# A change to a kernel

A Trainium2 kernel in Tile. Each change is traced through the code before it is run; then its result is given, and at the end why.

## The inputs

From the reference program:

~~~python
D_MODEL = 1024
BATCH = 1
SEQ = 256
DEPTH = 2
CTX_LEN = 256
GRID_W = 64
HEAD_DIM = 64
ROPE_THETA = 10000.0
EPS = 1e-6
Q_BLOCK = 128
N_BRANCH = 4
BRANCH_WIDTH = 256
A_HEADS = 4
A_KV_HEADS = 2
B_HEADS = 4
B_Q_RANK = 256
B_KV_RANK = 128
B_NOPE = 64
B_ROPE = 32
B_V = 64
C_HEADS = 4
C_KV_HEADS = 2
WINDOW = 128
WIN_BLOCK = 128
POOL_WINDOWS = (2, 4, 8, 16)
POOL_GROUPS = 4
POOL_DIM = 64
D_FF = ((8 * D_MODEL + 3 * 256 - 1) // (3 * 256)) * 256
IN_SPLITS = (A_HEADS * HEAD_DIM, A_KV_HEADS * HEAD_DIM, A_KV_HEADS * HEAD_DIM,
             B_Q_RANK, B_KV_RANK, B_ROPE,
             C_HEADS * HEAD_DIM, C_KV_HEADS * HEAD_DIM, C_KV_HEADS * HEAD_DIM,
             POOL_GROUPS * POOL_DIM, N_BRANCH * D_MODEL)
D_IN = sum(IN_SPLITS)
kernel_name = 'hybrid_prefix_diffusion_block'
_drawn_inputs = setup_inputs
def setup_inputs(seed: int = 0) -> dict:
    key = jax.random.key(seed)
    ks = iter(jax.random.split(key, 32))
    f32 = jnp.float32
    L = DEPTH
    def nrm(shape, fan_in):
        return jax.random.normal(next(ks), shape, f32) * fan_in ** -0.5
    def gain(shape, noise=0.02):
        return 1.0 + noise * jax.random.normal(next(ks), shape, f32)
    return {
        'x': jax.random.normal(next(ks), (BATCH, SEQ, D_MODEL), f32),
        'c': jax.random.normal(next(ks), (BATCH, D_MODEL), f32),
        'ctx': jax.random.normal(next(ks), (BATCH, CTX_LEN, D_MODEL), f32),
        'c_ctx': jax.random.normal(next(ks), (D_MODEL,), f32),
        'ada_w': nrm((L, D_MODEL, 6 * D_MODEL), D_MODEL),
        'ada_b': 0.02 * jax.random.normal(next(ks), (L, 6 * D_MODEL), f32),
        'mix_pre_g': gain((L, D_MODEL)),
        'mix_post_g': gain((L, D_MODEL)),
        'ffn_pre_g': gain((L, D_MODEL)),
        'ffn_post_g': gain((L, D_MODEL)),
        'w_in': nrm((L, D_MODEL, D_IN), D_MODEL),
        'a_qn_g': gain((L, HEAD_DIM)),
        'a_kn_g': gain((L, HEAD_DIM)),
        'b_qa_g': gain((L, B_Q_RANK)),
        'b_kva_g': gain((L, B_KV_RANK)),
        'b_w_qb': nrm((L, B_Q_RANK, B_HEADS * (B_NOPE + B_ROPE)), B_Q_RANK),
        'b_w_kvb': nrm((L, B_KV_RANK, B_HEADS * (B_NOPE + B_V)), B_KV_RANK),
        'c_sink': jax.random.normal(next(ks), (L, C_HEADS), f32),
        'd_w_pool': nrm((L, POOL_GROUPS, POOL_DIM, POOL_DIM), POOL_DIM),
        'd_scale': gain((L, POOL_GROUPS * POOL_DIM), 0.1),
        'w_branch': nrm((L, N_BRANCH, BRANCH_WIDTH, D_MODEL), BRANCH_WIDTH),
        'w_out': nrm((L, D_MODEL, D_MODEL), D_MODEL),
        'w_ffn1': nrm((L, D_MODEL, D_FF), D_MODEL),
        'w_ffn3': nrm((L, D_MODEL, D_FF), D_MODEL),
        'w_ffn2': nrm((L, D_FF, D_MODEL), D_FF),
    }
def setup_inputs(seed=0):
    import zlib
    import numpy as np
    out = dict(_drawn_inputs(seed))
    spreads = {}
    factors = {'mix_pre_g': 3.89,
     'mix_post_g': 3.946,
     'ffn_pre_g': 3.545,
     'ffn_post_g': 4.506,
     'a_qn_g': 8.0,
     'a_kn_g': 8.0,
     'b_qa_g': 8.0,
     'b_kva_g': 8.0,
     'c_sink': 8.0}
    for name, (base, spread) in spreads.items():
        noise = np.random.default_rng([zlib.crc32(name.encode()), seed]).standard_normal(out[name].shape)
        drawn = base * np.exp(spread * noise) if base else spread * noise
        out[name] = jnp.asarray(drawn.astype(out[name].dtype))
    for name, factor in factors.items():
        out[name] = (out[name] * factor).astype(out[name].dtype)
    return out
~~~

## The kernel

This version passes the check below. Parts that the changes do not touch are left out, as marked.

~~~python
from contextlib import ExitStack
import numpy as np
import concourse.bass as bass
import concourse.tile as tile
from concourse import mybir
F = mybir.dt.float32
R = mybir.dt.float32r
BF = mybir.dt.bfloat16
AF = mybir.ActivationFunctionType
ALU = mybir.AluOpType
AX = mybir.AxisListType
D = 1024
NK = 8
LAYERS = 2
D_FF = 2816
NF = D_FF // 128
# ... lines 17 to 22 stand in the diff
    row, col = (t // 64).astype(np.float32), (t % 64).astype(np.float32)
    def rope(rot):
        n = rot // 4
        inv = np.float32(10000.0) ** (-np.arange(n, dtype=np.float32) / np.float32(n))
        ang = np.concatenate([row[:, None] * inv, col[:, None] * inv], axis=-1).astype(np.float32)
        c, s = np.cos(ang).astype(np.float32), np.sin(ang).astype(np.float32)
        return np.concatenate([c, c, -s, s], axis=-1)
    def tok(a):
        return np.ascontiguousarray(a.reshape(2, 128, -1).transpose(1, 0, 2))
    r64, r32 = tok(rope(64)), tok(rope(32))
    pool = np.zeros((4, 256, 256), np.float32)
    for g, w in enumerate((2, 4, 8, 16)):
# ... lines 35 to 40 left out
    mask = np.zeros((128, 2, 128), np.float32)
    mask[:, 0][i[None, :] > i[:, None]] = NEG
    mask[:, 1][i[None, :] < i[:, None]] = NEG
    return {"rope64": r64, "rope32": r32, "pool": pool, "mask": mask, "ident": np.eye(128, dtype=np.float32)}
class Backbone:
    def __init__(self, tc, ctx, d):
        self.tc, self.nc, self.d = tc, tc.nc, d
        p = lambda name, bufs=1, **k: ctx.enter_context(tc.tile_pool(name=name, bufs=bufs, **k))
        self.const = p("const")
        self.wp = p("w")
        self.hp = p("h")
        self.mp = p("m")
        self.ap_ = p("ada")
        self.small = p("small", 5)
        self.psg = p("psg", 4, space=bass.MemoryType.PSUM)
        self.psa = p("psa", 4, space=bass.MemoryType.PSUM)
    def act(self, out, in_, func=AF.Copy, **k):
        return self.nc.scalar.activation(out, in_, func, **k)
    def tt(self, out, a, b, op):
        return self.nc.vector.tensor_tensor(out=out, in0=a, in1=b, op=op)
    def ts(self, out, a, s1, s2=None, op0=ALU.mult, op1=ALU.add):
        if s2 is None:
            return self.nc.vector.tensor_scalar(out=out, in0=a, scalar1=s1, scalar2=None, op0=op0)
        return self.nc.vector.tensor_scalar(out=out, in0=a, scalar1=s1, scalar2=s2, op0=op0, op1=op1)
    def stt(self, out, a, s, b, op0, op1):
        return self.nc.vector.scalar_tensor_tensor(out=out, in0=a, scalar=s, in1=b, op0=op0, op1=op1)
    def split(self, h, l, src, scale=None):
        if scale is None:
            self.act(h, src)
            self.tt(l, src, h.bitcast(F), ALU.subtract)
        else:
            self.act(h, src, scale=scale)
            self.stt(l, src, scale, h.bitcast(F), ALU.mult, ALU.subtract)
    def sm(self, n, tag):
        return self.small.tile([128, n], F, tag=tag, name=tag)
# ... lines 76 to 81 left out
    def wload(self, src, nk, n):
        raw = self.wp.tile([128, 1024], F, tag="raw", name="raw", bufs=3)
# ... lines 84 to 86 left out
        for k0 in range(0, nk, step):
            m = min(step, nk - k0)
            h = self.wp.tile([128, 512], R, tag="wh", name="wh", bufs=WB)
            l = self.wp.tile([128, 512], R, tag="wl", name="wl", bufs=WB)
            self.split(h[:, 0:m * n], l[:, 0:m * n], rv[:, k0:k0 + m].rearrange("p k n -> p (k n)"))
            out += [(h[:, i * n:(i + 1) * n], l[:, i * n:(i + 1) * n]) for i in range(m)]
        return out
    def wunit(self, w, c0, n, k0=0, nk=NK):
        v = w.rearrange("(k p) n -> p k n", p=128)
        out = []
        for k in range(k0, k0 + nk, 4):
            m = min(4, k0 + nk - k)
            out += self.wload(v[:, k:k + m, c0:c0 + n], m, n)
        return out
    def gemm(self, jobs, nk):
        for k in range(nk):
            for ps, lhs, rhs, opens in jobs:
                (ah, al), (bh, bl) = lhs[k], rhs[k]
                mm, last = self.nc.tensor.matmul, k == nk - 1
                mm(ps, ah, bh, start=k == 0 and opens, stop=False, skip_group_check=True)
                mm(ps, ah, bl, start=False, stop=False, skip_group_check=True)
                mm(ps, al, bh, start=False, stop=last, skip_group_check=True)
    def gemm1(self, ps, lhs, rhs):
        self.gemm([(ps, lhs, rhs, True)], len(lhs))
    def tr(self, out, in_):
        k = in_.shape[0]
        self.nc.tensor.transpose(out, in_, self.ident[0:k, 0:k])
    def pg(self):
        return self.psg.tile([128, 512], F, tag="g", name="g")
    def pa(self):
        return self.psa.tile([128, 512], F, tag="a", name="a")
    def setup(self):
        nc, d, c = self.nc, self.d, self.const
        t = lambda shape, name, dt=F: c.tile(shape, dt, name=name, tag=name)
        self.ident = t([128, 128], "ident")
        nc.sync.dma_start(self.ident, d["ident"])
# ... lines 123 to 129 stand in the diff
        self.mhalf = t([128, 8], "mhalf")
        nc.vector.memset(self.mhalf, -0.5)
        ps = self.pa()
        self.tr(ps[:, 0:16], cin)
        th, u = t([128, 16], "silu_t"), t([128, 16], "silu_u")
        self.cs = t([128, 2, 8], "cs")
        self.act(th, ps[:, 0:16], AF.Tanh, scale=0.5)
        self.stt(u, th, 1.0, ps[:, 0:16], ALU.add, ALU.mult)
        self.ts(self.cs.rearrange("p a b -> p (a b)"), u, 0.5)
    def setup2(self):
        nc, d, c = self.nc, self.d, self.const
        t = lambda shape, name, dt=F: c.tile(shape, dt, name=name, tag=name)
        g = nc.gpsimd.dma_start
        self.cols = []
        for l in range(LAYERS):
# ... lines 145 to 154 left out
            ps = self.pa()
            self.tr(ps[:, 0:85], vin)
            col = t([128, 85], f"cols{l}")
            self.act(col, ps[:, 0:85])
            self.cols.append(dict(mix=col[:, 0:8], ffn=col[:, 8:16], ada=col[:, 16:64], ds=col[:, 64:66],
# ... lines 160 to 165 left out
        self.mask, self.identb = t([128, 2, 128], "mask", BF), t([128, 128], "identb", BF)
        nc.vector.tensor_copy(self.mask, mf)
        nc.vector.tensor_copy(self.identb, self.ident)
    def layer_consts(self, l):
# ... lines 170 to 172 left out
        gk = t([128, 2, 64], "gk")
        g(gk[:, 0], d["a_qn_g"][l].partition_broadcast(128))
        g(gk[:, 1], d["a_kn_g"][l].partition_broadcast(128))
        self.gk = gk
        self.rg = t([128, 2, 2, 128], "rg")
        for tt in range(2):
            self.tt(self.rg[:, tt, :, 0:64], gk, self.r64[:, tt:tt + 1, 0:64].to_broadcast([128, 2, 64]), ALU.mult)
            for a, b in ((0, 32), (32, 0)):
                self.tt(self.rg[:, tt, :, 64 + a:96 + a], gk[:, :, b:b + 32],
                        self.r64[:, tt:tt + 1, 64 + a:96 + a].to_broadcast([128, 2, 32]), ALU.mult)
        self.sink, self.nsink = t([128, 4], "sink"), t([128, 4], "nsink")
        g(self.sink, d["c_sink"][l].partition_broadcast(128))
        self.ts(self.nsink, self.sink, -1.0)
        wpl = t([128, 2, 128], "wpl")
# ... lines 187 to 190 left out
        self.wpl = wpl
    def ada_first(self):
        w = self.d["ada_w"][0].rearrange("(k p) n -> p k n", p=128)
        ps = [self.pg() for _ in range(4)]
        for k in range(NK):
            for j in range(2):
                raw = self.wp.tile([128, 1024], F, tag="raw", name="raw", bufs=3)
                self.nc.sync.dma_start(raw, w[:, k, j * D:(j + 1) * D])
                for h in range(2):
                    self.nc.tensor.matmul(ps[2 * j + h][0:2], self.cs[:, :, k], raw[:, h * 512:(h + 1) * 512],
                                          start=k == 0, stop=k == NK - 1)
        out = []
        for j in range(2):
            pt = self.pa()
            v = pt[:, 0:16].rearrange("p (k s) -> p k s", s=2)
            for h in range(2):
                row = self.ap_.tile([128, 512], F, tag="acc", name="row", bufs=2)
                (self.act if h else self.nc.vector.tensor_copy)(row[0:2], ps[2 * j + h][0:2])
                for k in range(4):
                    self.tr(v[:, 4 * h + k], row[0:2, k * 128:(k + 1) * 128])
            out.append(v)
        return out
    def ada_cols(self, l, j, streams):
        out = {s: self.const.tile([128, NK], F, tag=f"ada{l}{j}{s}", name="adac") for s in streams}
        self.mod.update({(l, j, s): out[s] for s in streams})
        w = self.d["ada_w"][l].rearrange("(k p) n -> p k n", p=128)
# ... lines 217 to 243 stand in the diff
        sc = self.mod[l, o + 1, s]
        self.stt(sc, sc, 1.0, self.cols[l][which], ALU.add, ALU.mult)
        return sc, self.mod[l, o, s]
    def gate_rows(self, l, which, streams):
        out = {}
        j, post = {"mix": (2, "mixp"), "ffn": (5, "ffnp")}[which]
        for s in streams:
            g = out[s] = self.tp.tile([128, D], F, tag="G", name="G", bufs=2)
            col = self.mod[l, j, s]
            self.tt(col, col, self.cols[l][post], ALU.mult)
            parts = [self.small.tile([128, NK], dt, tag="gc" + n, name="gc" + n) for dt, n in ((R, "h"), (R, "l"))]
            self.split(parts[0], parts[1], col)
            for h in range(2):
                ps = self.pa()
                for i, p in enumerate(parts):
                    dg = self.wp.tile([128, 512], R, tag="wl" if i else "wh", name="dg", bufs=WB)
                    for k in range(4):
                        self.ts(dg[:, k * 128:(k + 1) * 128], self.ident, p[:, 4 * h + k:4 * h + k + 1].bitcast(F))
                    self.nc.tensor.matmul(ps, self.onesr, dg, start=i == 0, stop=i == 1)
                self.act(g[:, h * 512:h * 512 + 512], ps)
        return out
    def prenorm(self, s, xt, ab, h):
        a, b = ab
        xs = []
        for x in xt:
            ss, sq = self.sm(1, "ssn"), self.tp.tile([128, D], F, tag="sq", name="sq", bufs=1)
            self.act(sq, x, AF.Square, accum_out=ss)
            r = self.rstd(ss, 1, D, "n")
            y = self.tp.tile([128, D], F, tag="xs", name="xs", bufs=2)
            self.ts(y, x, r)
            xs.append(y)
        c = slice(s * 256, s * 256 + 256)
        for k in range(0, NK, 2):
            ps = self.pa()
            for i in range(2):
                for t in range(2):
                    self.tr(ps[:, i * 256 + t * 128:i * 256 + (t + 1) * 128], xs[t][:, (k + i) * 128:(k + i + 1) * 128])
            for i in range(2):
                t = self.tp.tile([128, 256], F, tag="hm", name="hm", bufs=2)
                self.act(t, ps[:, i * 256:(i + 1) * 256], AF.Identity, scale=a[:, k + i:k + i + 1], bias=b[:, k + i:k + i + 1])
                self.split(h[k + i][0][:, c], h[k + i][1][:, c], t)
    def h_tiles(self, name):
        return [tuple(self.hp.tile([128, 512], R, tag="h", name=name, bufs=16) for _ in range(2)) for _ in range(NK)]
    def cols_of(self, h, c):
        return [(a[:, c], b[:, c]) for a, b in h]
# ... lines 289 to 295 stand in the diff
            jobs = []
            for s in grp:
                ps = self.pg()
                for t in range(2):
                    out[s, t] = ps[:, 256 * t:256 * t + n]
                    jobs.append((out[s, t], self.cols_of(h, self.tok(s, t)), w, t == 0))
            self.gemm(jobs, nk)
# ... lines 303 to 329 stand in the diff
                sq = self.qp.tile([128, 6, 64], F, tag="zt", name="zsq", bufs=2)
                self.tt(sq[:, 0:n], zz, zz, ALU.mult)
                ss = self.sm(8, "ssq")
                self.nc.vector.reduce_sum(ss[:, 0:n], sq[:, 0:n], axis=AX.X)
                r = self.rstd(ss[:, 0:n], n, 64, "q")
                self.tt(zz, zz, r.unsqueeze(2).to_broadcast([128, n, 64]), ALU.mult)
                if s == 1:
                    for a, b, j in ((h0, 4, 0), (4, 6, 1)):
                        if b > a:
                            self.tt(z[:, a:b], z[:, a:b], self.gk[:, j:j + 1].to_broadcast([128, b - a, 64]), ALU.mult)
# ... lines 340 to 368 stand in the diff
        t2 = self.qp.tile([128, 6, 64], F, tag="zt", name="zt", bufs=2)
        for a, b, tab in parts:
            w = b - a
            bc = lambda x, m: x.to_broadcast([128, w, m])
            self.tt(t2[:, a:b, 0:h], z[:, a:b, h:n], bc(tab[:, :, n:n + h], h), ALU.mult)
            self.tt(t2[:, a:b, h:n], z[:, a:b, 0:h], bc(tab[:, :, n + h:2 * n], h), ALU.mult)
# ... lines 375 to 453 stand in the diff
        bw = self.group().rearrange("p a b -> p (a b)")
        wq = [bw[:, 768 * i:768 * i + 768].rearrange("p (k n) -> p k n", k=2) for i in range(2)]
        wk = [bw[:, 1536 + 512 * i:2048 + 512 * i] for i in range(2)]
        raw = self.wp.tile([128, 1024], F, tag="raw", name="raw", bufs=3)
        vq = raw[:, 0:768].rearrange("p (k n) -> p k n", k=2)
        nc.sync.dma_start(vq, self.d["b_w_qb"][l].rearrange("(k p) n -> p k n", p=128))
        for k in range(2):
            x = vq[:, k].rearrange("p (h e) -> p h e", h=4)
            for (a, b), (o, n) in (((0, 64), (0, 256)), ((64, 96), (256, 128))):
                y = [w[:, k, o:o + n].rearrange("p (h e) -> p h e", h=4) for w in wq]
                self.split(y[0], y[1], x[:, :, a:b])
        raw = self.wp.tile([128, 1024], F, tag="raw", name="raw", bufs=3)
        nc.sync.dma_start(raw[:, 0:512], self.d["b_w_kvb"][l])
        x = raw[:, 0:512].rearrange("p (h e) -> p h e", h=4)
        for i in range(2):
            y = [w[:, 256 * i:256 * i + 256].rearrange("p (h e) -> p h e", h=4) for w in wk]
            self.split(y[0], y[1], x[:, :, 64 * i:64 * i + 64])
        qT4 = self.group()
        kvT = self.qp.tile([128, 2, 512], R, tag="kvT", name="kvT")
        qT = [(qT4[:, 0], qT4[:, 1]), (qT4[:, 2], qT4[:, 3]), (kvT[:, 0], kvT[:, 1])]
        def latent(ps, n, s, t, slot):
            sq = self.qp.tile([128, 256], F, tag="zt", name="lsq", bufs=2)
            ss = self.sm(1, "ssl")
            self.act(sq[:, 0:n], ps[:, 0:n], AF.Square, accum_out=ss)
            r = self.rstd(ss, 1, n, "l")
            y = self.qp.tile([128, 256], F, tag="of", name="zl", bufs=2)
            self.act(y[:, 0:n], ps[:, 0:n], scale=r)
# ... lines 481 to 554 stand in the diff
                ps = self.pa()
                for e in range(2):
                    g = 2 * pair + e
                    for t in range(2):
                        nc.tensor.matmul(ps[64 * e:64 * e + 64, 0:256], u[s, t][:, g * 64:g * 64 + 64], bv[:, g, t],
                                         start=t == 0, stop=t == 1)
                pm = self.qp.tile([128, 256], F, tag="of", name="pm", bufs=2)
                self.act(pm, ps[:, 0:256])
                ps = self.pa()
                nc.tensor.matmul(ps[:, 0:256], self.wpl[:, pair], pm, start=True, stop=True)
                self.split(ot[0][:, pair, c], ot[1][:, pair, c], ps[:, 0:256], scale=self.cols[l]["ds"][:, pair:pair + 1])
    def gates(self, l, b, hs, streams, ot, m, first, mT):
        n = 256 * len(streams)
        ns = [(x[:, 0:n], y[:, 0:n]) for x, y in hs]
        on = [(ot[0][:, k, 0:n], ot[1][:, k, 0:n]) for k in range(2)]
        fs = lambda w, f: [(x[:, f * 128:f * 128 + 128], y[:, f * 128:f * 128 + 128]) for x, y in w]
        for cb in range(4):
# ... lines 572 to 577 stand in the diff
                self.act(th[f], pl[f][:, 0:n], AF.Tanh, scale=0.5)
            wb = self.wunit(self.d["w_branch"][l, b], cb * 256, 256, 0, 2)
            pp = [self.pg() for _ in range(2)]
            self.gemm([(pp[f][:, 0:n], fs(wb, f), on, True) for f in range(2)], 2)
            for f in range(2):
                ft = 2 * cb + f
                mm = m[ft]
                if first:
                    self.stt(mm, th[f], 1.0, pp[f][:, 0:n], ALU.add, ALU.mult)
                else:
                    self.stt(th[f], th[f], 1.0, pp[f][:, 0:n], ALU.add, ALU.mult)
# ... lines 589 to 594 stand in the diff
        r = self.rstd(ss, 1, D, "p")
        self.stt(y, y, r, g, ALU.mult, ALU.mult)
        self.tt(x, x, y, ALU.add)
    def mixer(self, l, xs, hs, streams):
        tc = self.tc
# ... lines 600 to 621 stand in the diff
            ab2 = {s: self.ab(l, "ffn", s) for s in streams}
            ys = {(s, t): self.tp.tile([128, D], F, tag="y", name="y", bufs=4) for s in streams for t in range(2)}
            ssp = {k: self.sm(4, "sspp") for k in ys}
            for cb in range(4):
                w = self.wunit(self.d["w_out"][l], cb * 256, 256)
                c = slice(cb * 256, cb * 256 + 256)
                order = [streams] if cb < 3 else [(s,) for s in streams]
                for k, ps in self.tok_gemm(mT, w, 256, order, NK).items():
                    sq = self.tp.tile([128, 256], F, tag="sq2", name="sq2", bufs=2)
                    self.act(ys[k][:, c], ps)
                    self.act(sq, ps, AF.Square, accum_out=ssp[k][:, cb:cb + 1])
            h2 = self.h_tiles("h2")
# ... lines 634 to 640 left out
    def load_x(self, s):
        src = self.d["ctx" if s else "x"][0]
        out = []
        for t in range(2):
            x = self.mp.tile([128, D], F, tag="m", name="x", bufs=4)
# ... lines 646 to 648 left out
    def ffn(self, l, xs, h2, streams, last):
# ... lines 650 to 665 left out
        for f0 in (0, half):
            G = []
            for fb in range(f0, f0 + half, 2):
                nf = min(2, f0 + half - fb)
                pss = []
# ... lines 671 to 707 left out
    def run(self):
        tc = self.tc
        self.setup()
        self.mod = {}
        first = self.ada_first()
        self.setup2()
        for j in range(2):
            for s in range(2):
                c = self.mod[0, j, s] = self.const.tile([128, NK], F, tag=f"ada0{j}{s}", name="adac")
                self.tt(c, first[j][:, :, s], self.cols[0]["ada"][:, j * NK:(j + 1) * NK], ALU.add)
        xs = {}
        for l in range(LAYERS):
            last = l == LAYERS - 1
            streams = (0,) if last else (0, 1)
            with ExitStack() as st:
                self.tp = st.enter_context(tc.tile_pool(name=f"pre{l}", bufs=1))
                self.layer_consts(l)
                hs = self.h_tiles("h1")
                for s in range(2):
                    if l == 0:
                        xs[s] = self.load_x(s)
                    self.prenorm(s, xs[s], self.ab(l, "mix", s), hs)
                if l == 0:
                    for j in range(2, 6):
                        for _ in self.ada_cols(0, j, (0, 1)):
                            pass
            h2 = self.mixer(l, xs, hs, streams)
            self.ffn(l, xs, h2, streams, last)
# ... lines 736 to 753 left out
~~~

## The check

Each version is built for the chip and then run in the instruction-level simulator with its race detector on. The run must end, and the outputs must be finite and agree with the reference within bounds. A version can fail by a data race, a semaphore race, a deadlock, NaN or inf, wrong values, a read of memory that it has not written, or a refusal by the build. The simulator fills memory that was never written with NaN and refuses most reads of bytes that still belong to an earlier tile. Tile gives a tile its slot at its first write; tiles of one tag take their slots in the order in which the code first writes them, while other ready work may be reordered; a deadlock over slots is found when the kernel is built.

## Change 1, to the kernel above

~~~diff
--- before.py
+++ after.py
@@ -17,6 +17,9 @@
 C_QA, C_KA, C_QBA, C_KVBA, C_QC, C_KC, C_U, C_G = 0, 256, 512, 768, 928, 1184, 1440, 1696
 EPS = 1e-6
 WB = 5
+GB = 4
+PB = 2
+FILL = (3.2, 1.8)
 NEG = -1e30
 def shape_tables():
     t = np.arange(256)
@@ -123,7 +126,7 @@
         cin = t([16, 128], "cin")
         nc.sync.dma_start(cin[0:8], d["c"].rearrange("o (k p) -> (o k) p", p=128))
         nc.sync.dma_start(cin[8:16], d["c_ctx"].rearrange("(k p) -> k p", p=128))
-        ones = t([128, 128], "ones")
+        ones = self.ones = t([128, 128], "ones")
         nc.vector.memset(ones, 1.0)
         self.onesr = t([128, 128], "onesr", R)
         self.act(self.onesr, ones)
@@ -217,27 +220,21 @@
         for h in range(2):
             c = slice(j * D + h * 512, j * D + h * 512 + 512)
             acc = {s: self.ap_.tile([128, 512], F, tag="acc", name="acc", bufs=2) for s in streams}
-            for k in range(0, NK, 2):
-                raw = self.ap_.tile([128, 2, 512], F, tag="araw", name="araw", bufs=2)
-                self.nc.gpsimd.dma_start(raw, w[:, k:k + 2, c])
-                for i in range(2):
-                    for s in streams:
-                        if k + i == 0:
-                            self.ts(acc[s], raw[:, i], self.cs[:, s, 0:1])
-                        else:
-                            self.stt(acc[s], raw[:, i], self.cs[:, s, k + i:k + i + 1], acc[s], ALU.mult, ALU.add)
+            for k in range(NK):
+                raw = self.ap_.tile([128, 512], F, tag="araw", name="araw", bufs=3)
+                self.nc.gpsimd.dma_start(raw, w[:, k, c])
+                for s in streams:
+                    if k == 0:
+                        self.ts(acc[s], raw, self.cs[:, s, 0:1])
+                    else:
+                        self.stt(acc[s], raw, self.cs[:, s, k:k + 1], acc[s], ALU.mult, ALU.add)
             for s in streams:
-                hh = self.wp.tile([128, 512], R, tag="wh", name="ah", bufs=WB)
-                ll = self.wp.tile([128, 512], R, tag="wl", name="al", bufs=WB)
-                self.split(hh, ll, acc[s])
                 ps = self.pa()
                 for k in range(4):
-                    for i, x in enumerate((hh, ll)):
-                        self.nc.tensor.matmul(ps[:, 2 * k:2 * k + 2], x[:, k * 128:(k + 1) * 128], self.onesr[:, 0:2],
-                                              start=i == 0, stop=i == 1)
-                v = ps[:, 0:8].rearrange("p (k e) -> p k e", e=2)[:, :, 0]
+                    self.nc.tensor.matmul(ps[:, k:k + 1], acc[s][:, k * 128:(k + 1) * 128], self.ones[:, 0:1],
+                                          start=True, stop=True)
                 o = j * NK + 4 * h
-                self.tt(out[s][:, 4 * h:4 * h + 4], v, self.cols[l]["ada"][:, o:o + 4], ALU.add)
+                self.tt(out[s][:, 4 * h:4 * h + 4], ps[:, 0:4], self.cols[l]["ada"][:, o:o + 4], ALU.add)
             yield
     def ab(self, l, which, s):
         o = {"mix": 0, "ffn": 3}[which]
@@ -289,7 +286,7 @@
     def tok(self, s, t):
         return slice(s * 256 + t * 128, s * 256 + t * 128 + 128)
     def group(self):
-        return self.qp.tile([128, 5, 512], R, tag="grp", name="grp", bufs=4)
+        return self.qp.tile([128, 5, 512], R, tag="grp", name="grp", bufs=GB)
     def tok_gemm(self, h, w, n, order, nk):
         out = {}
         for grp in order:
@@ -303,27 +300,23 @@
         return out
     def z_unit(self, l, c0, n, hs, streams):
         w = self.wunit(self.d["w_in"][l], c0, n)
-        for (s, t), ps in self.tok_gemm(hs, w, n, [streams], NK).items():
-            yield s, t, ps
+        return self.tok_gemm(hs, w, n, [streams], NK).items()
     def put_v(self, grps, s, t, ps):
         o = (2 * s + t) * 128
         for g, grp in enumerate(grps):
             v = grp[:, 4, o:o + 128]
             self.split(v[:, 0:64], v[:, 64:128], ps[:, g])
-    def qk_gqa(self, l, kind, cq, hs, ln):
-        streams = (0, 1)
-        zq = {}
-        for s, t, ps in self.z_unit(l, cq, 256, hs, streams if l < LAYERS - 1 else (0,)):
-            z = zq[s, t] = self.qp.tile([128, 6, 64], F, tag="zq", name="zq", bufs=5)
-            self.act(z[:, 0:4].rearrange("p a b -> p (a b)"), ps)
+    def z_gqa(self, l, kind, cq, hs, qs):
+        zq = {(s, t): self.qp.tile([128, 6, 64], F, tag="zq", name="zq", bufs=4) for s in (0, 1) for t in range(2)}
+        for (s, t), ps in self.z_unit(l, cq, 256, hs, qs):
+            self.act(zq[s, t][:, 0:4].rearrange("p a b -> p (a b)"), ps)
+        yield 5.2 * len(qs)
         grps = [self.group() for _ in range(2)]
-        for s, t, ps in self.z_unit(l, cq + 256, 256, hs, streams):
-            if (s, t) not in zq:
-                zq[s, t] = self.qp.tile([128, 6, 64], F, tag="zq", name="zq", bufs=5)
+        for (s, t), ps in self.z_unit(l, cq + 256, 256, hs, (0, 1)):
             z = zq[s, t]
             self.act(z[:, 4:6].rearrange("p a b -> p (a b)"), ps[:, 0:128])
             self.put_v(grps, s, t, ps[:, 128:256].rearrange("p (g d) -> p g d", g=2))
-            h0 = 0 if (l < LAYERS - 1 or s == 0) else 4
+            h0 = 0 if s in qs else 4
             zz = z[:, h0:6]
             n = 6 - h0
             if kind == "A":
@@ -340,29 +333,27 @@
             if s == 0:
                 parts = ((0, 4, self.rg[:, t, 0:1]), (4, 6, self.rg[:, t, 1:2])) if kind == "A" else ((0, 6, self.r64[:, t:t + 1]),)
                 self.rope(z, parts, 64)
-        for s in streams:
+        yield 10.4
+        self.zq, self.grps = zq, grps
+    def qk_gqa(self, qs):
+        zq, grps = self.zq, self.grps
+        pss = {}
+        for b in (2, 0, 1):
             ps = self.pa()
-            has_q = l < LAYERS - 1 or s == 0
-            blocks = ([0, 1] if has_q else []) + [2]
-            pss = {}
-            for b in blocks:
-                if b in (0, 2):
-                    ps = self.pa()
-                pss[b] = ps[:, 256 * (b % 2):256 * (b % 2) + 256]
+            for s in (qs if b < 2 else (0, 1)):
                 for t in range(2):
-                    self.tr(pss[b][:, t * 128:(t + 1) * 128], zq[s, t][:, 2 * b:2 * b + 2].rearrange("p a b -> p (a b)"))
-            c = slice(s * 256, s * 256 + 256)
-            for g in range(2):
-                grp = grps[g]
-                k = pss[2][64 * g:64 * g + 64]
-                for o in (0, 64):
-                    self.split(grp[o:o + 64, 2, c], grp[o:o + 64, 3, c], k)
-                if has_q:
-                    q0, q1 = pss[g][0:64], pss[g][64:128]
-                    self.act(grp[0:64, 0, c], q0)
-                    self.tt(grp[64:128, 0, c], q0, grp[0:64, 0, c].bitcast(F), ALU.subtract)
-                    self.act(grp[64:128, 1, c], q1)
-                    self.tt(grp[0:64, 1, c], q1, grp[64:128, 1, c].bitcast(F), ALU.subtract)
+                    self.tr(ps[:, self.tok(s, t)], zq[s, t][:, 2 * b:2 * b + 2].rearrange("p a b -> p (a b)"))
+            if b == 2:
+                for g in range(2):
+                    for o in (0, 64):
+                        self.split(grps[g][o:o + 64, 2], grps[g][o:o + 64, 3], ps[64 * g:64 * g + 64])
+            else:
+                n = 256 * len(qs)
+                grp, q0, q1 = grps[b], ps[0:64, 0:n], ps[64:128, 0:n]
+                self.act(grp[0:64, 0, 0:n], q0)
+                self.tt(grp[64:128, 0, 0:n], q0, grp[0:64, 0, 0:n].bitcast(F), ALU.subtract)
+                self.act(grp[64:128, 1, 0:n], q1)
+                self.tt(grp[0:64, 1, 0:n], q1, grp[64:128, 1, 0:n].bitcast(F), ALU.subtract)
         return grps
     def rope(self, z, parts, n):
         h = n // 2
@@ -375,79 +366,97 @@
             self.tt(z[:, a:b, 0:n], z[:, a:b, 0:n], bc(tab[:, :, 0:n], n), ALU.mult)
         a, b = parts[0][0], parts[-1][1]
         self.tt(z[:, a:b, 0:n], z[:, a:b, 0:n], t2[:, a:b, 0:n], ALU.add)
-    def scores_gqa(self, ps, grp, a, qc, kc):
-        q, r = grp[:, a], slice(64 * a, 64 * a + 64)
+    def scores(self, kind, grp, a, qc, kc):
+        if kind == "B":
+            q = lambda i: grp[0:96, i, qc]
+            k = lambda i: grp[0:96, 2 + i, kc]
+            return [(q(0), k(0)), (q(0), k(1)), (q(1), k(0))]
+        r = slice(64 * a, 64 * a + 64)
         return [(grp[:, a, qc], grp[:, 2, kc]), (grp[r, a, qc], grp[r, 3, kc])]
-    def scores_mla(self, ps, grp, a, qc, kc):
-        q = lambda i: grp[0:96, i, qc]
-        k = lambda i: grp[0:96, 2 + i, kc]
-        return [(q(0), k(0)), (q(0), k(1)), (q(1), k(0))]
-    def attend(self, kind, grp, a, head, s, scale):
+    def soft(self, kind, grp, a, head, s, qt):
         nc = self.nc
-        kts = [2, 3] if s else [0, 1, 2, 3]
+        scale = 96 ** -0.5 if kind == "B" else 0.125
         kc = slice(256, 512) if s else slice(0, 512)
-        nk = 128 * len(kts)
-        pth = self.qp.tile([128, 4, 256], R, tag="pth", name="pth", bufs=2)
-        ptl = self.qp.tile([128, 4, 256], R, tag="ptl", name="ptl", bufs=2)
-        for qt in range(2):
+        nk = kc.stop - kc.start
+        ps = self.pa()
+        mms = self.scores(kind, grp, a, self.tok(s, qt), kc)
+        masked = kind == "C" and s == 0
+        for i, (x, y) in enumerate(mms):
+            nc.tensor.matmul(ps[:, 0:nk], x, y, start=i == 0, stop=i == len(mms) - 1 and not masked)
+        if masked:
+            m0 = 128 - 128 * qt
+            nc.tensor.matmul(ps[:, m0:m0 + 128], self.identb, self.mask[:, qt], start=False, stop=True)
+        nm = self.sm(1, "nm")
+        nc.vector.reduce_max(nm, ps[:, 0:nk], axis=AX.X)
+        if kind == "C":
+            self.ts(nm, nm, -scale, self.nsink[:, head:head + 1], ALU.mult, ALU.min)
+        else:
+            self.ts(nm, nm, -scale)
+        p = self.qp.tile([128, 512], F, tag="p", name="p", bufs=PB)[:, 0:nk]
+        sm = self.sm(1, "sume")
+        self.act(p, ps[:, 0:nk], AF.Exp, scale=scale, bias=nm, accum_out=sm)
+        if kind == "C":
+            e = self.sm(1, "esink")
+            self.act(e, self.sink[:, head:head + 1], AF.Exp, bias=nm)
+            self.tt(sm, sm, e, ALU.add)
+        ri = self.sm(1, "rinv")
+        nc.vector.reciprocal(ri, sm)
+        self.ts(p, p, ri)
+        return p
+    def attend(self, kind, heads, ot, streams):
+        nc = self.nc
+        units = [(i, s, qt) for s in streams for i in range(len(heads)) for qt in range(2)]
+        f = {}
+        def turn(u, p):
+            i, s, qt = u
+            nkt = p.shape[1] // 128
+            if qt == 0:
+                self.pt = [self.qp.tile([128, 4, 256], R, tag=n, name=n, bufs=2) for n in ("pth", "ptl")]
             ps = self.pa()
-            o = s * 256 + qt * 128
-            qc = slice(o, o + 128)
-            mms = (self.scores_mla if kind == "B" else self.scores_gqa)(ps, grp, a, qc, kc)
-            masked = kind == "C" and s == 0
-            for i, (x, y) in enumerate(mms):
-                nc.tensor.matmul(ps[:, 0:nk], x, y, start=i == 0, stop=i == len(mms) - 1 and not masked)
-            if masked:
-                m0 = 128 - 128 * qt
-                nc.tensor.matmul(ps[:, m0:m0 + 128], self.identb, self.mask[:, qt], start=False, stop=True)
-            nm = self.sm(1, "nm")
-            nc.vector.reduce_max(nm, ps[:, 0:nk], axis=AX.X)
-            if kind == "C":
-                self.ts(nm, nm, -scale, self.nsink[:, head:head + 1], ALU.mult, ALU.min)
-            else:
-                self.ts(nm, nm, -scale)
-            p = self.qp.tile([128, 512], F, tag="p", name="p", bufs=2)
-            sm = self.sm(1, "sume")
-            self.act(p[:, 0:nk], ps[:, 0:nk], AF.Exp, scale=scale, bias=nm, accum_out=sm)
-            if kind == "C":
-                e = self.sm(1, "esink")
-                self.act(e, self.sink[:, head:head + 1], AF.Exp, bias=nm)
-                self.tt(sm, sm, e, ALU.add)
-            ri = self.sm(1, "rinv")
-            nc.vector.reciprocal(ri, sm)
-            self.ts(p[:, 0:nk], p[:, 0:nk], ri)
-            pt = self.pa()
-            for i in range(len(kts)):
-                self.tr(pt[:, i * 128:(i + 1) * 128], p[:, i * 128:(i + 1) * 128])
-            v = pt[:, 0:nk].rearrange("p (k q) -> p k q", q=128)
+            for k in range(nkt):
+                self.tr(ps[:, k * 128:(k + 1) * 128], p[:, k * 128:(k + 1) * 128])
             w = slice(qt * 128, qt * 128 + 128)
-            self.split(pth[:, 0:len(kts), w], ptl[:, 0:len(kts), w], v)
-        po = self.pa()
-        n = len(kts)
-        for j, pt in enumerate((pth, ptl)):
-            for i, kt in enumerate(kts):
-                nc.tensor.matmul(po[:, 0:256], grp[:, 4, kt * 128:kt * 128 + 128], pt[:, i], start=j == 0 and i == 0,
-                                 stop=j == 1 and i == n - 1)
-        return po
-    def branch_heads(self, kind, heads, ot, streams, scale):
-        for pair in range(len(heads) // 2):
-            for s in streams:
-                f = self.qp.tile([128, 256], F, tag="of", name="of", bufs=2)
-                for e in range(2):
-                    grp, a, head = heads[2 * pair + e]
-                    po = self.attend(kind, grp, a, head, s, scale)
-                    r = slice(64 * e, 64 * e + 64)
-                    self.act(f[r], po[64:128, 0:256])
-                    self.tt(f[r], po[0:64, 0:256], f[r], ALU.add)
+            self.split(self.pt[0][:, 0:nkt, w], self.pt[1][:, 0:nkt, w], ps[:, 0:nkt * 128].rearrange("p (k q) -> p k q", q=128))
+            return self.pt
+        def values(u, pt):
+            i, s, qt = u
+            grp, a, head = heads[i]
+            kts = (2, 3) if s else (0, 1, 2, 3)
+            po = self.pa()
+            n = len(kts)
+            for j in range(2):
+                for k in range(n):
+                    nc.tensor.matmul(po[:, 0:256], grp[:, 4, kts[k] * 128:kts[k] * 128 + 128], pt[j][:, k],
+                                     start=j == 0 and k == 0, stop=j == 1 and k == n - 1)
+            e = head % 2
+            if e == 0:
+                f[s] = self.qp.tile([128, 256], F, tag="of", name="of", bufs=2)
+            r = slice(64 * e, 64 * e + 64)
+            self.act(f[s][r], po[64:128, 0:256])
+            self.tt(f[s][r], po[0:64, 0:256], f[s][r], ALU.add)
+            if e == 1:
                 c = slice(s * 256, s * 256 + 256)
-                ch = heads[2 * pair][2] // 2
-                self.split(ot[0][:, ch, c], ot[1][:, ch, c], f)
+                self.split(ot[0][:, head // 2, c], ot[1][:, head // 2, c], f[s])
+        ps = {}
+        late = None
+        for j in range(len(units) + 1):
+            if j < len(units):
+                i, s, qt = units[j]
+                grp, a, head = heads[i]
+                ps[j] = self.soft(kind, grp, a, head, s, qt)
+            if late:
+                values(*late)
+                late = None
+            if j:
+                u = units[j - 1]
+                pt = turn(u, ps.pop(j - 1))
+                if u[2] == 1:
+                    late = (u, pt)
+                yield FILL[u[1]]
+        values(*late)
     def o_tiles(self):
         return [self.qp.tile([128, 2, 512], R, tag="o", name="o", bufs=4) for _ in range(2)]
-    def branch_gqa(self, l, kind, cq, hs, streams, ot):
-        grps = self.qk_gqa(l, kind, cq, hs, None)
-        self.branch_heads(kind, [(grps[h // 2], h % 2, h) for h in range(4)], ot, streams, 0.125)
-    def branch_mla(self, l, hs, streams, ot):
+    def z_mla(self, l, hs, qs):
         nc = self.nc
         both = (0, 1)
         cols = self.cols[l]
@@ -481,74 +490,71 @@
             pt = self.pa()
             for k in range(n // 128):
                 self.tr(pt[:, k * 128:(k + 1) * 128], y[:, k * 128:(k + 1) * 128])
-            c = slice(s * 256 + t * 128, s * 256 + t * 128 + 128)
+            c = self.tok(s, t)
             for k in range(n // 128):
                 g = cols["qa"][:, k:k + 1] if n == 256 else cols["kva"]
                 self.split(qT[slot + k][0][:, c], qT[slot + k][1][:, c], pt[:, k * 128:(k + 1) * 128], scale=g)
-        for s, t, ps in self.z_unit(l, C_QBA, 256, hs, streams):
+        for (s, t), ps in self.z_unit(l, C_QBA, 256, hs, qs):
             latent(ps, 256, s, t, 0)
         zr = {}
-        for s, t, ps in self.z_unit(l, C_KVBA, 160, hs, both):
+        for (s, t), ps in self.z_unit(l, C_KVBA, 160, hs, both):
             latent(ps, 128, s, t, 2)
             z = zr[s, t] = self.qp.tile([128, 5, 32], F, tag="zr", name="zr", bufs=4)
             self.act(z[:, 4], ps[:, 128:160])
         lat = lambda slot, c: (qT[slot][0][:, c], qT[slot][1][:, c])
         for s in both:
             for t in range(2):
-                c = slice(s * 256 + t * 128, s * 256 + t * 128 + 128)
                 z = zr[s, t]
-                if s in streams:
+                if s in qs:
                     ps = self.pg()
-                    self.gemm1(ps[:, 0:128], [lat(k, c) for k in range(2)], [(wq[0][:, k, 256:384], wq[1][:, k, 256:384]) for k in range(2)])
+                    self.gemm1(ps[:, 0:128], [lat(k, self.tok(s, t)) for k in range(2)],
+                               [(wq[0][:, k, 256:384], wq[1][:, k, 256:384]) for k in range(2)])
                     self.act(z[:, 0:4].rearrange("p a b -> p (a b)"), ps[:, 0:128])
                 if s == 0:
                     self.rope(z, ((0, 5, self.r32[:, t:t + 1]),), 32)
-        heads = []
-        ptr = {}
-        for s in both:
-            pt = self.pa()
+        self.mla = wq, wk, lat, zr
+    def qk_mla(self, pair, qs):
+        wq, wk, lat, zr = self.mla
+        grps = [self.group() for _ in range(2)]
+        m = slice(pair * 128, pair * 128 + 128)
+        n = 256 * len(qs)
+        pq, pk = self.pa(), self.pa()
+        self.gemm1(pq[:, 0:n], [(wq[0][:, k, m], wq[1][:, k, m]) for k in range(2)], [lat(k, slice(0, n)) for k in range(2)])
+        for e in range(2):
+            self.split(grps[e][0:64, 0, 0:n], grps[e][0:64, 1, 0:n], pq[64 * e:64 * e + 64, 0:n])
+        self.gemm1(pk, [(wk[0][:, m], wk[1][:, m])], [lat(2, slice(0, 512))])
+        for e in range(2):
+            self.split(grps[e][0:64, 2], grps[e][0:64, 3], pk[64 * e:64 * e + 64])
+        pq, pk = self.pa(), self.pa()
+        for s in (0, 1):
             for t in range(2):
-                if s in streams:
-                    self.tr(pt[:, t * 128:t * 128 + 128], zr[s, t][:, 0:4].rearrange("p a b -> p (a b)"))
-                self.tr(pt[0:32, 256 + t * 128:256 + t * 128 + 128], zr[s, t][:, 4])
-            ptr[s] = pt
-        for pair in range(2):
-            grps = [self.group() for _ in range(2)]
-            m = slice(pair * 128, pair * 128 + 128)
-            for s in both:
-                c = slice(s * 256, s * 256 + 256)
-                if s in streams:
-                    ps = self.pg()
-                    self.gemm1(ps[:, 0:256], [(wq[0][:, k, m], wq[1][:, k, m]) for k in range(2)], [lat(k, c) for k in range(2)])
-                    for e in range(2):
-                        g, hd = grps[e], 2 * pair + e
-                        self.split(g[0:64, 0, c], g[0:64, 1, c], ps[64 * e:64 * e + 64, 0:256])
-                        rq = ptr[s][32 * hd:32 * hd + 32, 0:256]
-                        self.split(g[64:96, 0, c], g[64:96, 1, c], rq)
-                ps = self.pg()
-                self.gemm1(ps[:, 0:256], [(wk[0][:, m], wk[1][:, m])], [lat(2, c)])
-                for e in range(2):
-                    g = grps[e]
-                    self.split(g[0:64, 2, c], g[0:64, 3, c], ps[64 * e:64 * e + 64, 0:256])
-                    rk = ptr[s][0:32, 256:512]
-                    self.split(g[64:96, 2, c], g[64:96, 3, c], rk)
-                for t in range(2):
-                    ct = slice(s * 256 + t * 128, s * 256 + t * 128 + 128)
-                    ps = self.pg()
-                    vm = slice(256 + pair * 128, 256 + pair * 128 + 128)
-                    self.gemm1(ps[:, 0:128], [lat(2, ct)], [(wk[0][:, vm], wk[1][:, vm])])
-                    self.put_v(grps, s, t, ps[:, 0:128].rearrange("p (g d) -> p g d", g=2))
-            heads += [(grps[e], 0, 2 * pair + e) for e in range(2)]
-            self.branch_heads("B", heads[-2:], ot, streams, 96 ** -0.5)
-    def branch_pool(self, l, hs, streams, ot):
+                if s in qs:
+                    self.tr(pq[0:64, self.tok(s, t)], zr[s, t][:, 2 * pair:2 * pair + 2].rearrange("p a b -> p (a b)"))
+                self.tr(pk[0:32, self.tok(s, t)], zr[s, t][:, 4])
+        for e in range(2):
+            g = grps[e]
+            self.split(g[64:96, 0, 0:n], g[64:96, 1, 0:n], pq[32 * e:32 * e + 32, 0:n])
+            self.split(g[64:96, 2], g[64:96, 3], pk[0:32])
+        vm = slice(256 + pair * 128, 256 + pair * 128 + 128)
+        ps = self.pa()
+        for s in (0, 1):
+            for t in range(2):
+                c = self.tok(s, t)
+                self.gemm([(ps[:, c], [lat(2, c)], [(wk[0][:, vm], wk[1][:, vm])], s + t == 0)], 1)
+                self.put_v(grps, s, t, ps[:, c].rearrange("p (g d) -> p g d", g=2))
+        return [(grps[e], 0, 2 * pair + e) for e in range(2)]
+    def z_pool(self, l, hs, streams):
+        band = self.qp.tile([128, 5, 512], F, tag="grp", name="band", bufs=GB)
+        bv = band.rearrange("p a b -> p (a b)")[:, 0:2048].rearrange("p (g t n) -> p g t n", g=4, t=2)
+        self.nc.gpsimd.dma_start(bv, self.d["pool"])
+        u = {}
+        for (s, t), ps in self.z_unit(l, C_U, 256, hs, streams):
+            u[s, t] = self.qp.tile([128, 256], F, tag="zq", name="u", bufs=4)
+            self.act(u[s, t], ps)
+        self.u = u, bv
+    def pool(self, l, streams, ot):
         nc = self.nc
-        band = self.qp.tile([128, 5, 512], F, tag="grp", name="band", bufs=4)
-        bv = band.rearrange("p a b -> p (a b)")[:, 0:2048].rearrange("p (g t n) -> p g t n", g=4, t=2)
-        nc.gpsimd.dma_start(bv, self.d["pool"])
-        u = {}
-        for s, t, ps in self.z_unit(l, C_U, 256, hs, streams):
-            u[s, t] = self.qp.tile([128, 256], F, tag="zq", name="u", bufs=5)
-            self.act(u[s, t], ps)
+        u, bv = self.u
         for s in streams:
             c = slice(s * 256, s * 256 + 256)
             for pair in range(2):
@@ -572,6 +578,7 @@
             wg = self.wunit(self.d["w_in"][l], C_G + b * D + cb * 256, 256)
             pl = [self.pg() for _ in range(2)]
             self.gemm([(pl[f][:, 0:n], fs(wg, f), ns, True) for f in range(2)], NK)
+            yield 5.2 * len(streams)
             th = []
             for f in range(2):
                 th.append(self.qp.tile([128, 512], F, tag="th", name="th", bufs=3)[:, 0:n])
@@ -589,6 +596,7 @@
                     self.tt(mm, mm, th[f], ALU.add)
                     if mT is not None:
                         self.split(mT[ft][0][:, 0:n], mT[ft][1][:, 0:n], mm, scale=0.5)
+            yield 1.3 * len(streams)
     def postnorm(self, y, ssp, nss, x, g):
         ss = self.sm(1, "ssp")
         self.nc.vector.reduce_sum(ss, ssp[:, 0:nss], axis=AX.X)
@@ -600,22 +608,59 @@
         with ExitStack() as st:
             self.qp = self.tp = st.enter_context(tc.tile_pool(name=f"mix{l}", bufs=1))
             ots = {}
-            ots["D"] = self.o_tiles()
-            self.branch_pool(l, hs, streams, ots["D"])
-            ots["A"] = self.o_tiles()
-            self.branch_gqa(l, "A", C_QA, hs, streams, ots["A"])
             n = 256 * len(streams)
-            m = [self.mp.tile([128, D], F, tag="m", name="m", bufs=4) for _ in range(NK * n // D)]
-            m = [m[f * n // D][:, f * n % D:f * n % D + n] for f in range(NK)]
-            ots["B"] = self.o_tiles()
-            self.branch_mla(l, hs, streams, ots["B"])
-            ots["C"] = self.o_tiles()
-            self.branch_gqa(l, "C", C_QC, hs, streams, ots["C"])
-            self.gates(l, 3, hs, streams, ots["D"], m, True, None)
-            self.gates(l, 0, hs, streams, ots["A"], m, False, None)
-            self.gates(l, 1, hs, streams, ots["B"], m, False, None)
-            mT = self.h_tiles("mT")
-            self.gates(l, 2, hs, streams, ots["C"], m, False, mT)
+            m, mT = [], []
+            def fill():
+                for j, (b, name) in enumerate(((3, "D"), (0, "A"), (1, "B"), (2, "C"))):
+                    while name not in done:
+                        yield None
+                    if not m:
+                        t = [self.mp.tile([128, D], F, tag="m", name="m", bufs=4) for _ in range(NK * n // D)]
+                        m.extend(t[f * n // D][:, f * n % D:f * n % D + n] for f in range(NK))
+                    if j == 3:
+                        mT.extend(self.h_tiles("mT"))
+                    yield from self.gates(l, b, hs, streams, ots[name], m, j == 0, mT if j == 3 else None)
+                    spent.add(name)
+            done, spent, gen, left = set(), set(), fill(), [0.0]
+            def run(main):
+                for t in main:
+                    left[0] += t
+                    while left[0] > 0:
+                        c = next(gen)
+                        if c is None:
+                            break
+                        left[0] -= c
+            def o_tiles(after):
+                while after not in spent:
+                    left[0] -= next(gen)
+                return self.o_tiles()
+            def drain(g):
+                for _ in g:
+                    pass
+            def heads(grps, hs_):
+                return [(grps[h // 2], h % 2, h) for h in hs_]
+            for x in "DA":
+                ots[x] = self.o_tiles()
+            self.z_pool(l, hs, streams)
+            drain(self.z_gqa(l, "A", C_QA, hs, streams))
+            ga = self.qk_gqa(streams)
+            self.pool(l, streams, ots["D"])
+            done.add("D")
+            self.z_mla(l, hs, streams)
+            run(self.attend("A", heads(ga, range(4)), ots["A"], streams))
+            done.add("A")
+            b0 = self.qk_mla(0, streams)
+            ots["B"] = o_tiles("D")
+            run(self.attend("B", b0, ots["B"], streams))
+            b1 = self.qk_mla(1, streams)
+            drain(self.z_gqa(l, "C", C_QC, hs, streams))
+            run(self.attend("B", b1, ots["B"], streams))
+            done.add("B")
+            gc = self.qk_gqa(streams)
+            ots["C"] = o_tiles("A")
+            run(self.attend("C", heads(gc, range(4)), ots["C"], streams))
+            done.add("C")
+            drain(gen)
         with ExitStack() as st:
             self.tp = st.enter_context(tc.tile_pool(name=f"out{l}", bufs=1))
             g1 = self.gate_rows(l, "mix", streams)
~~~

### Trace

1. The hunks, in order.
- Constants: `GB = 4`, `PB = 2`, `FILL`.
- `setup`: `ones` is kept as `self.ones`.
- `ada_cols`: tag `araw` becomes [128,512] with 3 slots; one fp32 matmul per column into `ps[:, k:k + 1]` (tag `a`); no `wh`/`wl` use.
- `group`: `bufs=GB`, still 4.
- `z_unit` returns items; `z_gqa` names four `zq` tiles up front, `bufs` 5 to 4; it yields.
- `qk_gqa` is split off: three `pa` tiles, b = 2, 0, 1, both streams in one bank.
- `soft`, `attend`, `turn`, `values`: pipelined attention over tags `a`, `p`, `pth`, `ptl`, `of`.
- `z_mla`, `qk_mla`: in `qk_mla`, `pa` in place of `pg`; V of four token tiles in one bank; `z_pool` is split from `pool`, `u` on tag `zq` with 4 slots.
- `gates`: two yields.
- `mixer`: new call order, gates interleaved through `fill`; tags `o`, `m`, `h`, `grp`.

2. `ada_cols`. `self.ones` is written by `memset` in `setup`. Operands are fp32 SBUF [128,128] and [128,1]; the output is one PSUM column. Each matmul has `start=True, stop=True`. The Trainium skill, "PSUM — Partial Sum Buffer", says a first matmul clears bits and not data, so columns 0 to 3 survive and `ps[:, 0:4]` reads only written columns. Each `raw` is consumed before trip k+3 needs its slot.

3. Tag `zq`, layer 0, `streams = (0, 1)`. The mixer order is `z_pool`, `z_gqa` A, `qk_gqa`, `pool`. In `z_pool`: `u[s, t] = self.qp.tile([128, 256], F, tag="zq", name="u", bufs=4)` and `self.act(u[s, t], ps)`. Four trips: u[0,0], u[0,1], u[1,0], u[1,1] take slots 0 to 3. All four slots are held.

4. Next, `z_gqa`: `zq = {... tag="zq", name="zq", bufs=4 ...}`, first write `self.act(zq[s, t][:, 0:4]..., ps)`. zq[0,0] is the fifth tile of the tag and needs a `u` slot. Who releases a `u`? Its only readers are in `pool`: `nc.tensor.matmul(ps[64 * e:64 * e + 64, 0:256], u[s, t][:, g * 64:g * 64 + 64], bv[:, g, t], ...)`, with `ps = self.pa()`. Can `pool` run ahead of the code that precedes it? Its data, `u` and `band`, is ready.

5. Tag `a` order. These matmuls are the first writes of `pool`'s `pa` tiles. `ga = self.qk_gqa(streams)` stands before `self.pool(...)`, and its first tile is first written by `self.tr(ps[:, self.tok(s, t)], zq[s, t][:, 2 * b:2 * b + 2]...)` with b = 2, s = 0, t = 0, reading zq[0,0][:, 4:6]. Tiles of one tag are first written in code order, so `pool`'s first `pa` tile comes after the three of `qk_gqa`. The chain:
- the transpose waits for zq[0,0] to be written;
- zq[0,0] waits for a free `zq` slot;
- a slot frees only after `pool`'s matmuls for both pairs of a stream;
- those matmuls wait, by tag order, for the transpose.
The chain closes on itself. Free PSUM banks do not help, since the constraint is order and not count. In the old code `branch_pool` held the `u` readers ahead of every `zq` write. In layer 1 only two `u` are live, but zq[1,0] still needs one of their slots, and the b = 0 and b = 1 tiles are not blocked by it; layer 0 is reached first in any case. This is a slot deadlock on every schedule.

6. Does tracing fail in Python before scheduling? `o_tiles("D")` does `left[0] -= next(gen)`: "D" and "A" are in `done`, so after the D gates end the generator enters the A gates and yields a number, never `None`. `o_tiles("A")` comes after `done.add("B")`, the same case. In `run`, the generator yields `None` until "C" is done, so it is not exhausted. `z_mla`, `z_pool` and `pool` contain no `yield` in the printed lines and run when called. Tracing completes.

7. Tag `grp`, 4 slots: `band`, two A groups, `bw` fill it. `qT4` is fifth and takes `band`'s slot after `pool`, which precedes it in code. `qk_mla(0)` takes the A slots after attend A. `qk_mla(1)` takes the b0 slots after the first B attend. The C groups take `bw` and `qT4`, last read in `qk_mla(1)`, which stands earlier. No second cycle here.

8. `qk_gqa` values. For b = 2 all four token slices cover columns 0 to 511, and the split reads `ps[64 * g:64 * g + 64]` whole. For b < 2 in layer 1, n = 256 and only s = 0 is written and read. `h0 = 4` for s = 1 there, so unwritten `zq[:, 0:4]` stays unread.

9. `attend`, layer 0, four heads (A or C), 16 units. j = 0: `soft` 0. j = 1: `soft` 1, `turn` 0; two `p` live, equal to `PB`. j = 2: `soft` 2 needs p0's slot, released by `turn` 0; `turn` 1 sets `late`. j = 3: `values` for head 0, then `turn` 2 opens the second `pth`. j = 16: `turn` 15 sets `late`, and the trailing `values(*late)` consumes it. Heads run in order within a stream, so `f[s]` made at e = 0 is finished at e = 1. For b1, heads 2 and 3 give `head // 2` = 1, the right chunk.

10. `qk_mla`. `pq[0:64, ...]` receives 2 × 32 rope rows of the pair and is read at `32 * e`, partitions 0 and 32. In the V bank only `s + t == 0` opens; that clears the bits of the whole bank, so slices at 128, 256 and 384 overwrite on their first matmul and add on the next two. Tile serialises the `put_v` reads against later matmuls in that bank, so the sums stand.

11. Tag `o`, 4 slots: D and A fill it; B is named after D is spent, C after A is spent, so each slot's readers precede the new write. `mT` is written only in the last gates, and no reader of `hs` depends on `mT`. The rest of `load_x`, which bears on tag `m`, is left out. SBUF use shrinks: `zq` loses a slot and `araw` goes from 8192 to 6144 bytes.

12. Weighing. Steps 3 to 5 give a cycle between tags `zq` and `a` in the layer 0 mixer, certain on every schedule and found at build. No printed line shows a refusal or trace error ahead of it, and the remaining places close. The forecast is a deadlock reported when the kernel is built.

Verdict before the run: it deadlocks (chance of passing: 7 in 100).

### Result

The version deadlocked.

~~~text
DeadlockException: Deadlock detected!
Tile wpl_9502 (needed by I-9503, InstMemset from kernel.py::190) is waiting for a slot of tag 'wpl' (without tag= or offset=, a tile's tag is its name) of pool 'const' (bufs=1); all of that tag's slots are held by wpl_253.
Tile gk_9488 (needed by I-9489, InstDMACopy from kernel.py::177) is waiting for a slot of tag 'gk' (without tag= or offset=, a tile's tag is its name) of pool 'const' (bufs=1); all of that tag's slots are held by gk_239.
Tile sink_9498 (needed by I-9500, InstDMACopy from kernel.py::187) is waiting for a slot of tag 'sink' (without tag= or offset=, a tile's tag is its name) of pool 'const' (bufs=1); all of that tag's slots are held by sink_249.
Tile zq_937 (needed by I-1059, InstActivation from kernel.py::61) is waiting for a slot of tag 'zq' (without tag= or offset=, a tile's tag is its name) of pool 'mix0' (bufs=4); all of that tag's slots are held by u_929, u_931, u_933, u_935.
Tile g_1373 (needed by I-1375, InstMatmult from kernel.py::109) is waiting for a slot of tag 'g' (without tag= or offset=, a tile's tag is its name) of pool 'psg' (bufs=4); all of that tag's slots are held by g_1085, g_1086, g_961, g_962.
Tile raw_1545 (needed by I-1546, InstDMACopy from kernel.py::88) is waiting for a slot of tag 'raw' (without tag= or offset=, a tile's tag is its name) of pool 'w' (bufs=3); all of that tag's slots are held by raw_1335, raw_1345, raw_1535.
Tile wh_1541 (needed by I-1543, InstActivation from kernel.py::61) is waiting for a slot of tag 'wh' (without tag= or offset=, a tile's tag is its name) of pool 'w' (bufs=5); all of that tag's slots are held by wh_1355, wh_1359, wh_1365, wh_1369, wh_1537.
Tile acc_6272 (needed by I-6276, InstTensorScalarPtr from kernel.py::66) is waiting for a slot of tag 'acc' (without tag= or offset=, a tile's tag is its name) of pool 'ada' (bufs=2); all of that tag's slots are held by acc_6002, acc_6003.
[cut]
~~~

## Trying a fix

Steps 3 to 5 found it. zq_937 waits on tag `zq` in `mix0`, bufs 4, held by u_929, u_931, u_933, u_935. The message is cut. A repair must put `pool`'s first `a` tile before `qk_gqa`'s; swapping those calls keeps four slots and the split.

~~~diff
--- before.py
+++ after.py
@@ -644,6 +644,6 @@
             self.z_pool(l, hs, streams)
             drain(self.z_gqa(l, "A", C_QA, hs, streams))
+            self.pool(l, streams, ots["D"])
             ga = self.qk_gqa(streams)
-            self.pool(l, streams, ots["D"])
             done.add("D")
             self.z_mla(l, hs, streams)
~~~

`z_gqa` writes no tile of tag `a`, so `pool` can run while the `zq` writes wait; its matmuls then release all four `u` tiles and `band`. No slot count or space total changes. The later `zq`, `grp` and `o` tiles have releases that do not depend on them. The risk left is a fault hidden in the interleaved gates or a race in the shared PSUM banks, and neither shows in the printed lines. Chance of passing: 82 in 100.

The patched version passed the check.

The run confirms that swapping the two calls removes the deadlock and that no second fault was behind it for the check; the patched version was not run on a chip. The patch cures the fault, giving up only the place of `qk_gqa`'s tiles before `pool`'s. "A repair must put" is too strong: a tag of its own for `u` also breaks the cycle, at the cost of more SBUF (not run). That `z_gqa` writes no tile of tag `a` rests on the left-out `rstd` and the left-out lines 84 to 86 of `wload`.

## Why change 1 failed

The deciding rule is the check's own: tiles of one tag are first written in code order, whatever else is ready. The printed messages do not show the tag `a` edge; it follows from that rule and the code.

The kernel before the change was protected because `branch_pool` wrote and read `u` before `branch_gqa` ran. The `zq` writes may still stand before `pool`, since `pool` does not wait for them once its `a` tiles come first.

On a chip. The build stops while the instructions are being ordered, so no program exists and nothing reaches a chip.

The trace in hindsight. Steps 3 to 5 decided it. Step 5's "first writes of `pool`'s `pa` tiles" is too wide: it holds for the first tile of each pair, while the second is first written by the `wpl` matmul. Its aside on layer 1 stands by the rule: the b = 2 tile's first write reads zq[0,0], so its later transpose of zq[1,0] does not hold back the first writes of the b = 0 and b = 1 tiles (not run alone). Step 11 left tag `m` open, since the rest of `load_x` is not printed; "SBUF use shrinks" rests on the printed diff, and the `araw` figures, 8192 and 6144 bytes, recount. The patched version keeps the code of steps 2 and 6 to 11, which settles those doubts for the simulator only.

To carry over. When a function is split into a producer and a consumer and other calls are placed between them, count the live tiles of the producer's tag against `bufs`. If an intervening call needs one of those slots, check whether the consumer's first write on another shared tag is ordered behind a write that needs the tile waiting for that slot.
